# A change to a kernel

A Trainium2 kernel in Tile for eight cores. Each change is traced through the code before it is run; then its result is given, and at the end why.

## The reference

~~~python
import jax, jax.numpy as jnp
from jax import lax
import numpy as np
D_MODEL = 2048
BATCH = 1
SEQ = 256
DEPTH = 1
N_MIXERS = 2
N_A_LAYERS = (DEPTH + N_MIXERS - 1) // N_MIXERS
N_B_LAYERS = DEPTH // N_MIXERS
HGRN_EXPAND = 128
HGRN_HEADS = D_MODEL // HGRN_EXPAND
HGRN_KEY_DIM = HGRN_HEADS * HGRN_EXPAND
HGRN_HEAD_V = D_MODEL // HGRN_HEADS
CHUNK = 64
CONV_WIDTH = 3
FFN_DIM = 5632
EPS = 1e-6
kernel_name = "bidir_hgrn2_shortconv_convffn_hybrid"
def rmsnorm(x, w):
    x32 = x.astype(jnp.float32)
    y = x32 * lax.rsqrt(jnp.mean(x32 * x32, axis=-1, keepdims=True) + EPS)
    return (y * w.astype(jnp.float32)).astype(x.dtype)
def dwconv3(z, w):
    L = z.shape[1]
    zp = jnp.pad(z, ((0, 0), (1, 1), (0, 0)))
    return w[0] * zp[:, :L] + w[1] * zp[:, 1:L + 1] + w[2] * zp[:, 2:]
def chunked_gated_recurrence(q, k, log_f, v):
    N, H, L, K = q.shape
    V = v.shape[-1]
    n_chunks = L // CHUNK
    def to_chunks(t):
        return t.reshape(N, H, n_chunks, CHUNK, t.shape[-1]).transpose(2, 0, 1, 3, 4)
    causal_in_chunk = jnp.tril(jnp.ones((CHUNK, CHUNK), dtype=bool))[:, :, None]
    def step(S, inp):
        qi, ki, gi, vi = inp
        b = jnp.cumsum(gi, axis=2)
        inter = jnp.einsum('nhtk,nhkv->nhtv', qi * jnp.exp(b), S)
        diff = b[:, :, :, None, :] - b[:, :, None, :, :]
        decay = jnp.exp(jnp.where(causal_in_chunk, diff, -jnp.inf))
        scores = jnp.einsum('nhtk,nhsk,nhtsk->nhts', qi, ki, decay)
        intra = jnp.einsum('nhts,nhsv->nhtv', scores, vi)
        b_last = b[:, :, -1]
        k_dec = ki * jnp.exp(b_last[:, :, None, :] - b)
        S_new = jnp.exp(b_last)[..., None] * S + jnp.einsum('nhck,nhcv->nhkv', k_dec, vi)
        return S_new, inter + intra
    S0 = jnp.zeros((N, H, K, V), jnp.float32)
    _, o = lax.scan(step, S0, (to_chunks(q), to_chunks(k), to_chunks(log_f), to_chunks(v)))
    return o.transpose(1, 2, 0, 3, 4).reshape(N, H, L, V)
def hgrn2_mixer(h, w_in, w_out, g_norm_w, lb_fwd, lb_bwd):
    B_, L, _ = h.shape
    K, D = HGRN_KEY_DIM, D_MODEL
    u = h @ w_in
    q, f_f, f_b, v, g = jnp.split(u, [K, 2 * K, 3 * K, 3 * K + D], axis=-1)
    q = jax.nn.silu(q)
    def gates(f_raw, lb):
        f = lb + (1.0 - lb) * jax.nn.sigmoid(f_raw.astype(jnp.float32))
        return 1.0 - f, jnp.log(f)
    k_f, lf_f = gates(f_f, lb_fwd)
    k_b, lf_b = gates(f_b, lb_bwd)
    def heads(t, d):
        return t.reshape(t.shape[0], L, HGRN_HEADS, d).transpose(0, 2, 1, 3).astype(jnp.float32)
    rev = lambda t: t[:, ::-1]
    qs = heads(jnp.concatenate([q, rev(q)], axis=0), HGRN_EXPAND)
    ks = heads(jnp.concatenate([k_f, rev(k_b)], axis=0), HGRN_EXPAND)
    ls = heads(jnp.concatenate([lf_f, rev(lf_b)], axis=0), HGRN_EXPAND)
    vs = heads(jnp.concatenate([v, rev(v)], axis=0), HGRN_HEAD_V)
    o = chunked_gated_recurrence(qs, ks, ls, vs)
    o = o[:B_] + o[B_:, :, ::-1]
    o = o.transpose(0, 2, 1, 3)
    gh = g.reshape(B_, L, HGRN_HEADS, HGRN_HEAD_V)
    o = rmsnorm(o, g_norm_w) * jax.nn.silu(gh.astype(jnp.float32))
    return o.reshape(B_, L, D).astype(h.dtype) @ w_out
def short_conv_mixer(h, w_in, w_conv, w_out):
    u = h @ w_in
    gate_b, gate_c, x_in = jnp.split(u, 3, axis=-1)
    z = dwconv3(gate_c * x_in, w_conv)
    return (gate_b * z) @ w_out
def conv_ffn(h, w_in, w_conv, w_out):
    up = dwconv3(h @ w_in, w_conv)
    gate, val = jnp.split(up, 2, axis=-1)
    return (jax.nn.silu(gate) * val) @ w_out
def setup_float32(seed: int = 0) -> dict:
    key = jax.random.key(0)
    ks = jax.random.split(key, 16)
    D, K, F = D_MODEL, HGRN_KEY_DIM, FFN_DIM
    nrm = lambda k, shape, scale: jax.random.normal(k, shape, jnp.float32) * scale
    return {
        "x": nrm(ks[0], (BATCH, SEQ, D), 1.0),
        "hgrn_w_in": nrm(ks[1], (N_A_LAYERS, D, 3 * K + 2 * D), D ** -0.5),
        "hgrn_w_out": nrm(ks[2], (N_A_LAYERS, D, D), D ** -0.5),
        "hgrn_gnorm": 1.0 + nrm(ks[3], (N_A_LAYERS, HGRN_HEAD_V), 0.02),
        "hgrn_lower_bounds": nrm(ks[4], (2, N_A_LAYERS, K), 1.0),
        "sconv_w_in": nrm(ks[5], (N_B_LAYERS, D, 3 * D), D ** -0.5),
        "sconv_w_conv": nrm(ks[6], (N_B_LAYERS, CONV_WIDTH, D), CONV_WIDTH ** -0.5),
        "sconv_w_out": nrm(ks[7], (N_B_LAYERS, D, D), D ** -0.5),
        "ffn_w_in": nrm(ks[8], (DEPTH, D, 2 * F), D ** -0.5),
        "ffn_w_conv": nrm(ks[9], (DEPTH, CONV_WIDTH, 2 * F), CONV_WIDTH ** -0.5),
        "ffn_w_out": nrm(ks[10], (DEPTH, F, D), F ** -0.5),
        "norm_pre_mix": 1.0 + nrm(ks[11], (DEPTH, D), 0.02),
        "norm_post_mix": 1.0 + nrm(ks[12], (DEPTH, D), 0.02),
        "norm_pre_ffn": 1.0 + nrm(ks[13], (DEPTH, D), 0.02),
        "norm_post_ffn": 1.0 + nrm(ks[14], (DEPTH, D), 0.02),
    }
def reference_float32(x, hgrn_w_in, hgrn_w_out, hgrn_gnorm, hgrn_lower_bounds,
              sconv_w_in, sconv_w_conv, sconv_w_out,
              ffn_w_in, ffn_w_conv, ffn_w_out,
              norm_pre_mix, norm_post_mix, norm_pre_ffn, norm_post_ffn):
    lb = jnp.cumsum(jax.nn.softmax(hgrn_lower_bounds.astype(jnp.float32), axis=1), axis=1)
    lb = lb - lb[:, :1]
    for i in range(DEPTH):
        j = i // N_MIXERS
        h = rmsnorm(x, norm_pre_mix[i])
        if i % N_MIXERS == 0:
            m = hgrn2_mixer(h, hgrn_w_in[j], hgrn_w_out[j], hgrn_gnorm[j], lb[0, j], lb[1, j])
        else:
            m = short_conv_mixer(h, sconv_w_in[j], sconv_w_conv[j], sconv_w_out[j])
        x = x + rmsnorm(m, norm_post_mix[i])
        h = rmsnorm(x, norm_pre_ffn[i])
        x = x + rmsnorm(conv_ffn(h, ffn_w_in[i], ffn_w_conv[i], ffn_w_out[i]), norm_post_ffn[i])
    return x
_drawn_inputs = setup_float32
def setup_float32(seed=0):
    import zlib
    import numpy as np
    out = dict(_drawn_inputs(seed))
    spreads = {}
    factors = {'hgrn_gnorm': 3.392, 'norm_post_mix': 3.532, 'norm_pre_ffn': 3.352, 'norm_post_ffn': 4.829}
    for name, (base, spread) in spreads.items():
        noise = np.random.default_rng([zlib.crc32(name.encode()), seed]).standard_normal(out[name].shape)
        drawn = base * np.exp(spread * noise) if base else spread * noise
        out[name] = __import__('jax').numpy.asarray(drawn.astype(out[name].dtype))
    for name, factor in factors.items():
        out[name] = (out[name] * factor).astype(out[name].dtype)
    return out
def setup_inputs():
    return {k: jnp.asarray(v).astype(jnp.bfloat16) for k, v in setup_float32(0).items()}
def reference(**inputs):
    out = reference_float32(**{k: v.astype(jnp.float32) for k, v in inputs.items()})
    return jax.tree.map(lambda v: v.astype(jnp.bfloat16), out)
~~~

## The kernel

This version passes the check below. Parts that the changes do not touch are left out, as marked.

~~~python
import dataclasses
import ml_dtypes
import numpy as np
import concourse.bass as bass
import concourse.tile as tile
from concourse import mybir
BF = mybir.dt.bfloat16
F32 = mybir.dt.float32
AF = mybir.ActivationFunctionType
ALU = mybir.AluOpType
AX = mybir.AxisListType
GROUPS = [list(range(8))]
D = 2048
SEQ = 256
FFN = 5632
FL = FFN // 8
# ... lines 17 to 31 left out
def _segment_table():
    t = np.arange(128)
    out = np.zeros((128, 9, 128), np.float32)
    def fill(slot, h, parity):
        for col in range(128):
            blk = col // h
            lo, hi = blk * h, blk * h + h
            odd = (blk % 2) if parity is None else parity
            out[(t >= lo) & (t <= col) if odd else (t > col) & (t < hi), slot, col] = 1.0
    for slot, lvl in LEVELS:
        fill(slot, 1 << lvl, None)
    fill(4, 128, 0)
    fill(8, 128, 1)
    return out.reshape(128, -1).astype(ml_dtypes.bfloat16)
def _block_masks():
    m = np.zeros((128, 5, 32), np.float32)
    full = np.zeros((128, 128), np.float32)
    for p in range(128):
        s = p % 32
        for lvl in range(5):
            h = 1 << lvl
            for t in range(32):
# ... lines 54 to 56 left out
                if t_odd != s_odd:
                    m[p, lvl, t] = 1.0
# ... lines 59 to 69 left out
def kernel(tc: tile.TileContext, ins: dict, outs: list) -> None:
# ... lines 71 to 76 left out
    x2d = ins["x"][0]
    w_in = ins["hgrn_w_in"][0]
    w_out = ins["hgrn_w_out"][0]
    f_in = ins["ffn_w_in"][0]
    f_out = ins["ffn_w_out"][0]
    f_cv = ins["ffn_w_conv"][0]
    mult, add = ALU.mult, ALU.add
    sync_edge = mybir.DependencyInfo(mybir.DependencyClass.Sync, mybir.DependencyReason.DATA)
    with (
        tc.tile_pool(name="const", bufs=1) as cst,
        tc.tile_pool(name="keep", bufs=1) as kp,
        tc.psum_pool(name="banks", bufs=1) as pp,
    ):
# ... lines 90 to 99 left out
        rowsC = cst.tile([6, FL], BF, name="rowsC")
# ... lines 101 to 118 left out
        wO1 = kp.tile([128, 16, 256], BF, name="wO1")
        wFA = kp.tile([128, 16, 2, 384], BF, name="wFA")
        wFB = kp.tile([128, 16, 2, 320], BF, name="wFB")
        wFm = kp.tile([128, 16, 2, 64], BF, name="wFm")
        wG = kp.tile([128, 8, 5, 256], BF, name="wG")
        wG2 = kp.tile([128, 4, 256], BF, name="wG2")
        malls = [kp.tile([128, 8, (T + 1) // 2 * 2], F32, name=f"mall{hf}") for hf, (_, T) in enumerate(HALVES)]
        stalls = [kp.tile([128, 8, 8], F32, name=f"stall{hf}") for hf in range(2)]
        msts = [kp.tile([128, 2, 4], F32, name=f"mst{hf}") for hf in range(2)]
        mms = [kp.tile([128, (T + 1) // 2 * 2], F32, name=f"mm{hf}") for hf, (_, T) in enumerate(HALVES)]
        sps = [kp.tile([128, 2, 4, T], BF, name=f"sp{hf}") for hf, (_, T) in enumerate(HALVES)]
        yall = [kp.tile([128, 8, SEQ], BF, name=f"yall{i}") for i in range(2)]
        def rsqrt(dst, src, scale=1.0):
            nc.scalar.activation(dst, src, AF.Ln, scale=scale, bias=epst[0 : src.shape[0], :])
            return nc.scalar.activation(dst, dst, AF.Exp, scale=-0.5)
        xv = x2d.rearrange("(g p) d -> p g d", p=128)
        wv = w_in.rearrange("(c p) (s n) -> p c s n", p=128, s=5)
        def stat_mm(pst, hf, ct, ks, first):
            t0, T = HALVES[hf]
            nj = NJ[hf]
            for j in range(2):
                lo = 0 if j == 0 else T - nj
                for k in ks:
                    nc.tensor.matmul(pst[0:nj, j, k : k + 1], sps[hf][:, ct, k, lo : lo + nj], (mean2 if k == 1 else mean1)[:], start=first and j == 0 and k == ks[0], stop=ct == 1, skip_group_check=True)
        def ffw(c, j):
            if j < 10:
                w, k = (wFA, j % 5) if j % 5 < 3 else (wFB, j % 5 - 3)
                return w[:, c, j // 5, k * 128 : k * 128 + 128]
            return wFm[:, c].rearrange("p s n -> p (s n)")
        def pair(jj):
            return (jj, jj + 5) if jj < 5 else (10,)
        T0 = HALVES[0][1]
        def input_term(cs):
            for c in cs:
# ... lines 153 to 165 stand in the diff
            load_x(nc.scalar, 0, 1)
            load_x(nc.scalar, 1, 1)
            load_x(nc.scalar, 2, 2)
            tc.keep_in_program_order(nc.scalar.preload_act_table_set("natural_log_exp_and_others"))
            nc.sync.dma_start(rowsA[:], ins["norm_pre_mix"][0].rearrange("(c p) -> c p", p=128))
            nc.sync.dma_start(ident[:], idn_c[:, :])
            pid = nc.sync.partition_id()
            for i in range(4):
                for s in range(2):
                    load_w(wA[:, 4 * i : 4 * i + 4, s], 1 + s, i)
                if i < 2:
                    load_x(nc.sync, 2 * i + 4, 2)
            nc.sync.dma_start(segt[:, 0], seg_c[:, :].rearrange("p (b c) -> p b c", b=9))
            for i in range(4):
# ... lines 180 to 201 stand in the diff
            for m in mms + msts:
                nc.gpsimd.memset(m[:], 0.0)
            nc.gpsimd.memset(mean1[:], 1.0 / D)
            nc.gpsimd.memset(mean2[:], 2.0 / D)
            nc.gpsimd.memset(onesb[:], 1.0)
            nc.gpsimd.memset(onesf[:], 1.0)
            pidg = nc.gpsimd.partition_id()
            nc.gpsimd.dma_start(rowsB[0:16, :], ins["norm_pre_ffn"][0].rearrange("(c p) -> c p", p=128))
            nc.gpsimd.dma_start(rowsB[16:18, :], ins["norm_post_mix"][0].rearrange("(c p) -> c p", p=128))
            nc.gpsimd.dma_start(rowsB[18:20, :], ins["norm_pre_ffn"][0].rearrange("(c p) -> c p", p=128)[bass.ds(pidg * 2, 2), :])
            nc.gpsimd.dma_start(rowsB[20:21, :], ins["hgrn_gnorm"][:, :])
            nc.gpsimd.dma_start(rowsC[:], f_cv.rearrange("t (s n) -> (t s) n", s=2)[:, bass.ds(pidg * FL, FL)])
            nc.gpsimd.dma_start(nwb[:], ins["norm_post_ffn"][0].partition_broadcast(128))
            nc.gpsimd.dma_start(par[:], par_c[bass.ds(pidg, 1), :, :].rearrange("o p k -> (o p) k"))
            def pick(ap, h, odd):
                return ap.rearrange("p d (b two h) -> p d b two h", two=2, h=h)[:, :, :, odd, :]
            for slot, lvl in LEVELS + ((4, 7), (8, 7)):
                h = 1 << lvl
                for odd in range(2):
                    if h == 128:
                        if odd != (slot == 8):
                            continue
                        a, b, c = segt[:, 1, slot], segt[:, 0, slot], ident[:]
                    else:
                        a, b, c = (pick(v, h, odd)[:, 0] for v in (segt[:, 1, slot : slot + 1], segt[:, 0, slot : slot + 1], ident[:].unsqueeze(1)))
                    nc.gpsimd.tensor_tensor(a, b, c, ALU.subtract if odd else add)
            xw0 = s1.tile([128, 16, SEQ], BF, name="xw0")
            junk = s1.tile([128, 128], BF, name="junk")
            ssq0 = cst.tile([128, 2], F32, name="ssq0")
            r0 = cst.tile([128, 2], F32, name="r0")
# ... lines 232 to 237 left out
            qr = s1.tile([128, 2, 256], BF, name="qr")
            vs = wBf[:, 0:512].rearrange("p (g n) -> p g n", g=2)
            Gt = wBf[:, 512:1024].rearrange("p (g n) -> p g n", g=2)
            S = [s1.tile([128, 3, 256], BF, name=f"S{i}") for i in range(2)]
            kd = s1.tile([128, 2, 256], BF, name="kd")
            AT = wBf[:, 1024:2048].rearrange("p (a b c) -> p a b c", a=2, b=2)
            spread = [s1.tile([128, 2, 4, 32], BF, name=f"spread{i}") for i in range(2)]
            comp = s1.tile([128, 2, 2, 32], BF, name="comp")
            yr = [s1.tile([128, 2, 128], BF, name=f"yr{i}") for i in range(2)]
            ysb = [s1.tile([128, SEQ], BF, name=f"ysb{i}") for i in range(2)]
            with tc.tile_pool(name="tmp", bufs=2) as tp:
# ... lines 249 to 254 left out
                for c2 in range(8):
                    pt = bank(TR, [128, 2, 256], BF, "pt")
                    for cc in range(2):
                        for g in range(2):
                            c = 2 * c2 + cc
                            nc.tensor.transpose(pt[:, cc, g * 128 : g * 128 + 128], xr[g][:, c * 128 : c * 128 + 128], ident[:])
                    nc.vector.tensor_copy(xT[:, 2 * c2 : 2 * c2 + 2, :], pt[:])
                    for cc in range(2):
                        c = 2 * c2 + cc
                        nc.vector.tensor_scalar(xw0[:, c, :], xT[:, c, :], colsA[:, c : c + 1], None, mult)
                pr1 = bank(TR, [128, 22], BF, "pr1")
# ... lines 266 to 272 stand in the diff
                for c in range(16):
                    for g in range(2):
                        nc.tensor.matmul(pf[g][:], xw0[:, c, g * 128 : g * 128 + 128], wA[:, c].rearrange("p s n -> p (s n)"), start=c == 0, stop=c == 15)
                nc.vector.tensor_mul(w12[:], colsB[:, 16:18], colsB[:, 18:20])
                for c in range(16):
                    nc.vector.tensor_scalar(xT[:, c, :], xT[:, c, :], colsB[:, c : c + 1], None, mult)
                pr2 = bank(TR, [128, 7, 8], BF, "pr2")
                for j in range(7):
                    lo = j * 128 if j < 6 else 576
                    n = min(128, FL - lo)
                    nc.tensor.transpose(pr2[0:n, j, 0:6], rowsC[:, lo : lo + n], ident[0:6, 0:6])
# ... lines 284 to 286 left out
                es = {}
                def proj(dst, w, lo, hi):
                    for i in range(lo, hi):
                        c, g = i // 2, i % 2
                        nc.tensor.matmul(dst[:, g, :], xw0[:, c, g * 128 : g * 128 + 128], w(c), start=i == 0, stop=c == 15, skip_group_check=True)
                def work():
                    for i in range(32):
                        nc.tensor.matmul(pg[:, i % 2, :], xw0[:, i // 2, (i % 2) * 128 : (i % 2) * 128 + 128], wC[:, i // 2, 1, :], start=i == 0, stop=i // 2 == 15, skip_group_check=True)
                        yield 2
                    for hd in range(2):
                        pv = bank(2 - hd, [128, 2, 128], F32, f"pv{hd}")
# ... lines 298 to 305 stand in the diff
                    n = min(n, left[0])
                    left[0] -= n
                    if not it:
                        it.append(work())
                    while n > 0:
                        n -= next(it[0])
                def silu_a(key, ps):
                    for g in range(2):
                        k = 2048 + 256 * (2 * "qg".index(key) + g)
                        e = scr[:, k : k + 256]
                        es[key, g] = e
                        nc.scalar.activation(e, ps[:, g, :], AF.Exp, scale=nr0[:, g : g + 1])
                        nc.vector.tensor_scalar(e, e, BIG, 1.0, ALU.min, add)
                def silu_b(key):
                    for g in range(2):
                        nc.scalar.activation(es[key, g], es[key, g], AF.Ln)
                def silu_c(key, ps, dst):
# ... lines 323 to 334 stand in the diff
                        for g in range(2):
                            nc.tensor.transpose(pk[:, 1 - d, g * 128 : g * 128 + 128], kr[:, g, d * 256 + hd * 128 : d * 256 + hd * 128 + 128], ident[:])
                    nc.vector.tensor_copy(S[hd][:, 0:3:2, :], pk[:])
                    nc.gpsimd.tensor_add(kd[:, hd, :], S[hd][:, 0, :], S[hd][:, 2, :])
                def queries(hd):
                    pqt = bank(TR, [128, 256], BF, "pqt")
                    for g in range(2):
# ... lines 342 to 371 stand in the diff
                    nc.vector.tensor_mul(prod[:], pc[:], mskt[:, 0:160].rearrange("p (l t) -> p l t", t=32).unsqueeze(1).to_broadcast([128, 2, 5, 32]))
                    with nc.allow_low_precision("masked terms, one per row"):
# ... lines 374 to 393 stand in the diff
                    af = AT[:, hd].rearrange("p a b -> p (a b)")
                    nc.scalar.copy(af[:, 128:384], paf[:, 128:384])
                    ad = af.rearrange("p (a b) -> p a b", b=128)[:, 0:4:3, :]
                    pd_ = paf.rearrange("p (a b) -> p a b", b=128)[:, 0:4:3, :]
                    nc.vector.tensor_mul(ad, pd_, mskt[:, 160:288].unsqueeze(1).to_broadcast([128, 2, 128]))
                    nc.vector.tensor_add(ad, ad, spread[hd][:].rearrange("p g j t -> p g (j t)"))
                def heads_out(hd, sg):
                    for g in range(2):
                        nc.tensor.matmul(po[hd][:, g, :], AT[:, hd, sg, g * 128 : g * 128 + 128], vs[:, sg, hd * 128 : hd * 128 + 128], start=g + sg == 0, stop=sg == 1, skip_group_check=True)
                def head_scale(hd):
                    so = tp.tile([128, 2], F32, name="so", tag="so")
                    for g in range(2):
                        nc.scalar.activation(junk[:, 0:128], po[hd][:, g, :], AF.Square, scale=128**-0.5, accum_out=so[:, g : g + 1])
# ... lines 407 to 414 left out
                def send_y(hd, py):
# ... lines 416 to 418 left out
                    with tc.collective(replica_groups=GROUPS, shared_outs=[yall[hd][:]], sems=1, stream=f"y{hd}") as cc:
                        inc = cc.remote_dma_broadcast_einops(yall[hd][:], ysb[hd][:], remote_sem=cc.sems[0], repeat="R p t -> S p R t")
                        cc.wait_inc(cc.sems[0], inc, acquire=[yall[hd][:]])
                ET = mybir.EngineType
                with tc.manual_schedule(engines={ET.PE, ET.Activation, ET.DVE}):
                    pq = bank(3, [128, 2, 256], F32, "pq")
                    ev = [scr[:, 512 * g : 512 * g + 512] for g in range(2)]
                    uv = [scr[:, 1024 + 512 * g : 1536 + 512 * g] for g in range(2)]
                    for g in range(2):
                        nc.scalar.activation(ev[g], pf[g][:], AF.Exp, scale=nr0[:, g : g + 1])
                        nc.vector.tensor_scalar(uv[g], ev[g], BIG, 1.0, ALU.min, add)
                    for g in range(2):
                        nc.scalar.activation(uv[g], uv[g], AF.Ln)
                        nc.vector.tensor_copy(L[:, g, :], uv[g])
                    for g in range(2):
                        nc.scalar.activation(uv[g], uv[g], AF.Exp, scale=-1.0)
# ... lines 435 to 488 stand in the diff
                        nc.gpsimd.tensor_mul(Gt[:, g, :], Gt[:, g, :], es["g", g])
                    for hf, (t0, T) in enumerate(HALVES):
                        nj = NJ[hf]
                        pst = bank(TR, [128, 2, 4], F32, "pst")
# ... lines 493 to 505 stand in the diff
                    for sg in range(2):
                        heads_out(1, sg)
                    head_scale(1)
                    pb0 = bank(5, [128, 2, 136], F32, "pb0")
                    input_term(range(0, 4))
                    py1 = turned(1)
                    send_y(1, py1)
        with (
            tc.tile_pool(name="stage2", bufs=1) as s2,
            tc.tile_pool(name="tmp2", bufs=2) as tp,
        ):
# ... lines 517 to 519 left out
            for hf, (t0, T) in enumerate(HALVES):
                acts.append(s2.tile([128, 6, 128], BF, name=f"act{hf}"))
                aalls.append(s2.tile([128, 8, 6, 128], BF, name=f"aall{hf}"))
            if True:
                mws = [s2.tile([128, 2, T], BF, name=f"mw{hf}") for hf, (_, T) in enumerate(HALVES)]
# ... lines 525 to 534 left out
                def wout(head, hf, ct):
                    t0, T = HALVES[hf]
                    for r in range(8):
                        nc.tensor.matmul(pms[hf][ct][:, 0:T], wO1[:, 2 * r + head, ct * 128 : ct * 128 + 128], yall[head][:, r, t0 : t0 + T], start=head + r == 0, stop=head == 1 and r == 7, skip_group_check=True)
                def payload(hf):
                    t0, T = HALVES[hf]
                    for ct in range(2):
# ... lines 542 to 544 left out
                        else:
                            nc.scalar.mul(msg, pms[hf][ct][:, 0:T], w12[:, ct : ct + 1])
                    with tc.collective(replica_groups=GROUPS, shared_outs=[malls[hf][:]], sems=1, stream=f"m{hf}") as cc:
                        inc = cc.remote_dma_broadcast_einops(malls[hf][:], mms[hf][:], remote_sem=cc.sems[0], repeat="R p t -> S p R t")
                        cc.wait_inc(cc.sems[0], inc, acquire=[malls[hf][:]])
                def post(hf):
                    t0, T = HALVES[hf]
                    sp, mw = sps[hf], mws[hf]
                    for ct in (1, 0):
# ... lines 554 to 556 left out
                        else:
                            nc.scalar.mul(mw[:, ct, :], pms[hf][ct][:, 0:T], wp)
                        nc.scalar.activation(sp[:, ct, 0, :], pms[hf][ct][:, 0:T], AF.Square)
# ... lines 560 to 562 left out
                def share(hf):
# ... lines 564 to 569 left out
                    with tc.collective(replica_groups=GROUPS, shared_outs=[stalls[hf][:]], sems=1, stream=f"s{hf}") as cc:
                        inc = cc.remote_dma_broadcast_einops(stalls[hf][:], mst[:].rearrange("p j k -> p (j k)"), remote_sem=cc.sems[0], repeat="R p t -> S p R t")
# ... lines 572 to 574 left out
                for hf, (t0, T) in enumerate(HALVES):
                    st_.append(s2.tile([65, 2, 4], F32, name=f"st{hf}"))
                    rr_.append(s2.tile([65, 2, 2], F32, name=f"rr{hf}"))
                    dg1_.append(s2.tile([65, 2, 65], BF, name=f"dg1{hf}"))
                    dg2_.append(s2.tile([65, 2, 65], F32, name=f"dg2{hf}"))
                    r1b_.append(s2.tile([128, T], BF, name=f"r1b{hf}"))
                    r2s.append(s2.tile([128, T], F32, name=f"r2{hf}"))
                    h2s.append(s2.tile([128, 16, T], BF, name=f"h2{hf}"))
# ... lines 583 to 591 left out
                def norm_a2(hf):
# ... lines 593 to 599 left out
                    for j in range(2):
                        lo = 0 if j == 0 else T - nj
                        nc.tensor.matmul(pb[:, lo : lo + nj], onesb[0:nj, :], dg1[0:nj, j, 0:nj], start=True, stop=True, skip_group_check=True)
# ... lines 603 to 617 left out
                def norm_c(hf):
# ... lines 619 to 624 left out
                    for j in range(2):
                        lo = 0 if j == 0 else T - nj
                        nc.tensor.matmul(pb[:, lo : lo + nj], onesf[0:nj, :], dg2[0:nj, j, 0:nj], start=True, stop=True, skip_group_check=True)
                    nc.scalar.copy(r2s[hf][:], pb[:])
                def mixed(i):
                    nc.scalar.copy(wFm[:, 4 * i : 4 * i + 4], wFB[:, 4 * i : 4 * i + 4, :, 256:320])
                def tap(j, t):
                    return cols2[:, j % 5, 2 * t + j // 5 : 2 * t + j // 5 + 1] if j < 10 else colsm[:, t : t + 1]
                def glue(hf, jj):
# ... lines 634 to 637 left out
                    for i, j in enumerate(js):
                        for t in range(2):
                            nc.scalar.mul(cv[t][:, i, :], z[:, j, a0 + t : a0 + t + 128], tap(j, t))
# ... lines 641 to 651 left out
                def send(hf, j0, j1):
                    a, al = acts[hf], aalls[hf]
                    with tc.collective(replica_groups=GROUPS, shared_outs=[al[:, :, j0:j1, :]], sems=1, stream=f"a{hf}{j0}") as cc:
                        inc = cc.remote_dma_broadcast_einops(al[:, :, j0:j1, :], a[:, j0:j1, :], remote_sem=cc.sems[0], repeat="R p j t -> S p R j t")
# ... lines 656 to 661 left out
                def up(hf, jj):
                    T = HALVES[hf][1]
                    pz = bank(ZB, [128, 2, 136], F32, "pz")
                    for i, j in enumerate(pair(jj)):
                        for c in range(16):
                            nc.tensor.matmul(pz[:, i, 0:T], ffw(c, j), h2s[hf][:, c, :], start=c + i == 0, stop=c == 15, skip_group_check=True)
                    scale_rows(hf, jj, pz)
                    glue(hf, jj)
                with tc.manual_schedule(engines={ET.PE, ET.Activation, ET.DVE}):
                    pa0 = bank(3, [128, 2, 136], F32, "pa0")
# ... lines 672 to 689 left out
                    for c in range(16):
                        for i, j in enumerate(pair(0)):
                            nc.tensor.matmul(pa0[:, i, 0:T0], ffw(c, j), mview(malls[0][:], 0)[:, c // 2, c % 2, :], start=c + i == 0, stop=c == 15, skip_group_check=True)
# ... lines 693 to 695 left out
                    def part(cs):
                        for c in cs:
                            for k in range(2):
                                for i, j in enumerate(pair(1 + k)):
                                    nc.tensor.matmul(pz[k][:, i, 0:T0], ffw(c, j), h2s[0][:, c, :], start=c + i == 0, stop=c == 15, skip_group_check=True)
# ... lines 701 to 715 left out
                    nc.vector.tensor_mul(za[:], pa0[:, :, 0:T0], r1b_[0][:].unsqueeze(1).to_broadcast(row))
                    nc.vector.tensor_add(za[:], za[:], b0[:])
                    nc.vector.tensor_mul(z[:, 0:6:5, 1 : 1 + T0], za[:], r2s[0][:].unsqueeze(1).to_broadcast(row))
                    norm_c(1)
                    for k in range(2):
                        piece(1, 2 * k, 2)
# ... lines 722 to 731 stand in the diff
                for jj in range(3, 6):
                    up(0, jj)
                send(0, 3, 6)
                x1r = s2.tile([128, 2, 256], BF, name="x1r")
                x1all = s2.tile([128, 8, 2, 256], BF, name="x1all")
# ... lines 737 to 741 left out
                with tc.collective(replica_groups=GROUPS, shared_outs=[x1all[:]], sems=1, stream="x1") as cc:
                    inc = cc.remote_dma_broadcast_einops(x1all[:], x1r[:], remote_sem=cc.sems[0], repeat="R p g t -> S p R g t")
# ... lines 744 to 759 left out
                def down(hf, n, pf2, js):
                    al = aalls[hf]
                    cs = slice(128 * n, 128 * n + 128)
                    for j in js:
                        for r in range(8 if j < 5 else 4):
                            if j < 5:
                                nc.tensor.matmul(pf2[:], al[:, r, j, :], wG[:, r, j, cs], start=j + r == 0, stop=False)
                            else:
                                nc.tensor.matmul(pf2[:], a5s[hf][:, r, :], wG2[:, r, cs], start=False, stop=r == 3)
                def power(hf, n, pf2):
# ... lines 770 to 773 left out
                    nc.scalar.activation(jk[:], pf2[:], AF.Square, scale=D**-0.5, accum_out=msg[:, 64:65])
                    nc.vector.tensor_mul(msg[:, 0:64].bitcast(BF), pf2[:], nwb[:, cs])
                    with tc.collective(replica_groups=GROUPS, shared_outs=[fin], sems=1, stream=f"f{hf}{n}") as cc:
                        inc = cc.remote_dma_broadcast_einops(fin, msg[:], remote_sem=cc.sems[0], repeat="R p t -> S p R t")
                        cc.wait_inc(cc.sems[0], inc, acquire=[fin])
                def first_sum(hf):
                    fs = nc.vector.tensor_reduce(bias[hf][:], fins[hf][:, 0, :, 64:65].rearrange("p r o -> p (r o)"), AX.X, add)
                    nc.vector.tensor_scalar(bias[hf][:], bias[hf][:], EPS, None, add)
                    for o in outs0 if hf else ():
                        tc.add_manual_dep(o.ins, fs.ins.name, sync_edge, reason="exchange first")
                def finish(hf):
# ... lines 785 to 787 left out
                    nc.scalar.activation(r3[:], r3[:], AF.Exp, scale=-0.5)
                    ob = tp.tile([128, 8, 256], BF, name="ob", tag="ob")
                    def scaled(eng, lo, hi):
                        eng(ob[:, lo:hi, :].rearrange("p r (n t) -> p n r t", n=2), fins[hf][:, :, lo:hi, 0:64].bitcast(BF), r3[:])
                    vmul = lambda o, i, sc: nc.vector.tensor_scalar(o, i, sc, None, mult)
                    scaled(nc.scalar.mul, 7, 8)
                    scaled(nc.scalar.mul, 5, 7)
                    nc.gpsimd.tensor_add(ob[:, 7, :], ob[:, 7, :], x1all[:, 7, hf, :])
                    for lo, hi in ((0, 3), (3, 5)):
                        scaled(vmul, lo, hi)
                        nc.vector.tensor_add(ob[:, lo:hi, :], ob[:, lo:hi, :], x1all[:, lo:hi, hf, :])
                        outs0.append(nc.sync.dma_start(ov[:, hf, lo:hi, :], ob[:, lo:hi, :]))
                    nc.vector.tensor_add(ob[:, 5:7, :], ob[:, 5:7, :], x1all[:, 5:7, hf, :])
                    outs0.append(nc.sync.dma_start(ov[:, hf, 5:8, :], ob[:, 5:8, :]))
# ... lines 802 to 818 left out
~~~

## The check

Each version is built for the chip and then run in the instruction-level simulator with its race detector on. The run must end, and the outputs must be finite and agree with the reference within bounds. A version can fail by a data race, a semaphore race, a deadlock, NaN or inf, wrong values, a read of memory that it has not written, or a refusal by the build. The simulator fills memory that was never written with NaN and refuses most reads of bytes that still belong to an earlier tile. Tile gives a tile its slot at its first write; tiles of one tag take their slots in the order in which the code first writes them, while other ready work may be reordered; a deadlock over slots is found when the kernel is built. The race detector takes semaphore waits and drains, with what follows from them, as order. Queue order serves between TensorE's matmuls and transposes, except in the row-tile case below; on another engine it does not order a compute instruction's write after an earlier compute instruction's read, whatever the distance. It also counts as data races, when nothing orders them, two engines on one PSUM bank and 32-partition quadrant, reads included; two matmuls from different row tiles of one tiling mode into one bank and quadrant; and two Pool instructions in which different Q7 cores both read or both write the same 16 partitions, the cores being counted from each operand's start partition. A wait on an engine's compute instruction covers its earlier compute instructions. Most reads of SBUF or PSUM bytes last written under another tensor's name are refused, padding included.

## Change 1, to the kernel above

~~~diff
--- before.py
+++ after.py
@@ -153,13 +153,14 @@
                 for i, j in enumerate(pair(0)):
                     nc.tensor.matmul(pb0[:, i, 0:T0], ffw(c, j), xT[:, c, 0:T0], start=c + i == 0, stop=c == 15, skip_group_check=True)
         with tc.tile_pool(name="stage1", bufs=1) as s1:
-            E = [s1.tile([128, 3, 9, 256], BF, name=f"E{i}") for i in range(2)]
-            xr = [E[1][:, g, 0:8, :].rearrange("p a b -> p (a b)") for g in range(2)]
+            E = [[s1.tile([128, 3, n, 256], BF, name=f"E{i}{p}") for p, n in enumerate((4, 5))] for i in range(2)]
             wA = s1.tile([128, 16, 2, 256], BF, name="wA")
             wB = s1.tile([128, 16, 256], BF, name="wB")
             wC = s1.tile([128, 16, 2, 256], BF, name="wC")
+            wCf = wC[:].rearrange("p c s n -> p (c s n)").rearrange("p (a g n) -> p a g n", a=2, g=2)
+            xr = [wCf[:, 0, g, :] for g in range(2)]
             def load_x(eng, lo, n):
-                eng.dma_start(E[1][:, 0:2, lo : lo + n, :].rearrange("p g a b -> p g (a b)"), xv[:, :, lo * 256 : (lo + n) * 256])
+                eng.dma_start(wCf[:, 0, :, lo * 256 : (lo + n) * 256], xv[:, :, lo * 256 : (lo + n) * 256])
             def load_w(dst, s, i):
                 nc.sync.dma_start(dst, wv[:, 4 * i : 4 * i + 4, s, bass.ds(pid * 256, 256)])
             nc.vector.memset(zero[:], 0.0)
@@ -180,22 +181,6 @@
                 load_w(wB[:, 4 * i : 4 * i + 4], 0, i)
             nc.sync.dma_start(xo[:], xv[:, :, bass.ds(pid * 256, 256)])
             nc.sync.dma_start(mskt[:], msk_c[:, :])
-            for s in (1, 0):
-                for i in range(4):
-                    load_w(wC[:, 4 * i : 4 * i + 4, s], 3 + s, i)
-            for i in range(4):
-                nc.sync.dma_start(wO1[:, 4 * i : 4 * i + 4], w_out.rearrange("(c p) n -> p c n", p=128)[:, 4 * i : 4 * i + 4])
-            fv = f_in.rearrange("(c p) (s n) -> p c s n", p=128, s=2)
-            wfd = []
-            for w, off, n in ((wFA, 0, 384), (wFB, 384, 320)):
-                for i in range(16):
-                    wfd.append(nc.sync.dma_start(w[:, i], fv[:, i, :, bass.ds(pid * FL + off, n)]))
-            for r in range(8):
-                wfd.append(nc.sync.dma_start(wG[:, r], f_out[r * FL : r * FL + 640, :].rearrange("(j p) n -> p j n", p=128)))
-            for i in range(2):
-                wfd.append(nc.sync.dma_start(wG2[64 * i : 64 * i + 64], f_out.rearrange("(r a q) n -> a q r n", a=2, q=FL)[i, 640:704]))
-            for i in range(16, len(wfd)):
-                tc.add_manual_dep(wfd[i].ins, wfd[i - 4 if i < 32 else i - 3].ins.name, sync_edge, reason="short queue")
             def hold(i, ins):
                 tc.add_manual_dep(wfd[i].ins, ins.ins.name, sync_edge, reason="exchange first")
             nc.gpsimd.memset(epst[:], EPS)
@@ -266,7 +251,23 @@
                 nc.tensor.transpose(pr1[:, 0:21], rowsB[:], ident[0:21, 0:21])
                 nc.vector.tensor_copy(colsB[:], pr1[:, 0:21])
                 for g in range(2):
-                    nc.scalar.activation(E[0][:, g, 0:8, :].rearrange("p a b -> p (a b)"), xr[g], AF.Square, accum_out=ssq0[:, g : g + 1])
+                    nc.scalar.activation(wCf[:, 1, g, :], xr[g], AF.Square, accum_out=ssq0[:, g : g + 1])
+                for s in (1, 0):
+                    for i in range(4):
+                        load_w(wC[:, 4 * i : 4 * i + 4, s], 3 + s, i)
+                for i in range(4):
+                    nc.sync.dma_start(wO1[:, 4 * i : 4 * i + 4], w_out.rearrange("(c p) n -> p c n", p=128)[:, 4 * i : 4 * i + 4])
+                fv = f_in.rearrange("(c p) (s n) -> p c s n", p=128, s=2)
+                wfd = []
+                for w, off, n in ((wFA, 0, 384), (wFB, 384, 320)):
+                    for i in range(16):
+                        wfd.append(nc.sync.dma_start(w[:, i], fv[:, i, :, bass.ds(pid * FL + off, n)]))
+                for r in range(8):
+                    wfd.append(nc.sync.dma_start(wG[:, r], f_out[r * FL : r * FL + 640, :].rearrange("(j p) n -> p j n", p=128)))
+                for i in range(2):
+                    wfd.append(nc.sync.dma_start(wG2[64 * i : 64 * i + 64], f_out.rearrange("(r a q) n -> a q r n", a=2, q=FL)[i, 640:704]))
+                for i in range(16, len(wfd)):
+                    tc.add_manual_dep(wfd[i].ins, wfd[i - 4 if i < 32 else i - 3].ins.name, sync_edge, reason="short queue")
                 rsqrt(r0[:], ssq0[:], 1.0 / D)
                 nc.vector.tensor_scalar(nr0[:], r0[:], -1.0, None, mult)
                 pf = [bank(1 + g, [128, 512], F32, f"pf{g}") for g in range(2)]
@@ -298,8 +299,9 @@
                         for g in range(2):
                             for c in range(16):
                                 nc.tensor.matmul(pv[:, g, :], xw0[:, c, g * 128 : g * 128 + 128], wC[:, c, 0, hd * 128 : hd * 128 + 128], start=g + c == 0, stop=c == 15, skip_group_check=True)
-                                if c == 15:
-                                    nc.scalar.mul(vs[:, g, hd * 128 : hd * 128 + 128], pv[:, g, :], r0[:, g : g + 1])
+                                if c + g == 16:
+                                    for k in range(2):
+                                        nc.scalar.mul(vs[:, k, hd * 128 : hd * 128 + 128], pv[:, k, :], r0[:, k : k + 1])
                                 yield 1
                 left = [128]
                 def fill(n, it=[]):
@@ -323,12 +325,14 @@
                     for g in range(2):
                         nc.scalar.activation(es[key, g], es[key, g], AF.Exp, scale=-1.0)
                         nc.vector.scalar_tensor_tensor(dst[:, g, :], ps[:, g, :], r0[:, g : g + 1], es[key, g], mult, mult)
+                def Ev(hd, slot):
+                    return E[hd][slot > 3][:, :, slot - 4 * (slot > 3), :]
                 def decay(hd, i):
                     part, d, g = i // 4, i // 2 % 2, i % 2
                     lo = 4 * part + (g if part else 0)
                     pd = bank(DB, [128, 4, 128], F32, "pd")
                     nc.tensor.matmul(pd[:], L[:, g, d * 256 + hd * 128 : d * 256 + hd * 128 + 128], segt[:, d, lo : lo + 4, :], start=True, stop=True)
-                    nc.scalar.activation(E[hd][:, 2 - 2 * d, lo : lo + 4, g * 128 : g * 128 + 128], pd[:], AF.Exp, scale=-1.0)
+                    nc.scalar.activation(E[hd][lo > 3][:, 2 - 2 * d, lo - 4 * (lo > 3) : lo + 4 - 4 * (lo > 3), g * 128 : g * 128 + 128], pd[:], AF.Exp, scale=-1.0)
                 def keys(hd):
                     pk = bank(TR, [128, 2, 256], BF, "pk")
                     for d in range(2):
@@ -342,30 +346,28 @@
                         nc.tensor.transpose(pqt[:, g * 128 : g * 128 + 128], qr[:, g, hd * 128 : hd * 128 + 128], ident[:])
                     nc.vector.tensor_copy(S[hd][:, 1, :], pqt[:])
                 def fold(hd, part):
-                    Eh = E[hd]
                     for slot, lvl in LEVELS[0:4] if part == 0 else LEVELS[4:]:
                         h = 1 << lvl
                         eng = nc.gpsimd if slot in (6, 7) else nc.vector
                         for odd in range(2):
                             o = slice(odd, odd + 2) if h < 32 else slice(0, 3, 2)
-                            eng.tensor_mul(pick(Eh[:, o, slot, :], h, odd), pick(Eh[:, 0:3:2, slot, :], h, odd), pick(S[hd][:, 1 - odd : 3 - odd, :], h, odd))
+                            eng.tensor_mul(pick(Ev(hd, slot)[:, o, :], h, odd), pick(Ev(hd, slot)[:, 0:3:2, :], h, odd), pick(S[hd][:, 1 - odd : 3 - odd, :], h, odd))
                     if part:
                         for slot, odd in ((4, 0), (8, 1)):
                             c = odd * 128
-                            nc.vector.tensor_mul(Eh[:, 0:3:2, slot, c : c + 128], Eh[:, 0:3:2, slot, c : c + 128], S[hd][:, 1 - odd : 3 - odd, c : c + 128])
+                            nc.vector.tensor_mul(Ev(hd, slot)[:, 0:3:2, c : c + 128], Ev(hd, slot)[:, 0:3:2, c : c + 128], S[hd][:, 1 - odd : 3 - odd, c : c + 128])
                 def near(hd):
-                    Eh = E[hd]
                     pc = bank(4 + hd, [128, 2, 5, 32], F32, "pc")
                     for g in range(2):
                         for j in range(4):
                             o = g * 128 + j * 32
                             for lvl, slot in enumerate((0, 1, 2, 3, 5)):
-                                v = Eh[:, 0, slot, o : o + 32].rearrange("p (b two h) -> p b two h", two=2, h=1 << lvl)
-                                step = 2 * 9 * 256
+                                v = Ev(hd, slot)[:, 0, o : o + 32].rearrange("p (b two h) -> p b two h", two=2, h=1 << lvl)
+                                step = 2 * 256 * (4 if slot < 4 else 5)
                                 ap = [list(d) for d in v.ap]
                                 ap[2][0] += step
                                 v = dataclasses.replace(v, ap=ap)
-                                nc.tensor.matmul(pc[32 * j : 32 * j + 32, g, lvl, :], Eh[:, 1, slot, o : o + 32], v, start=True, stop=True, skip_group_check=True, tile_position=(0, 32 * j))
+                                nc.tensor.matmul(pc[32 * j : 32 * j + 32, g, lvl, :], Ev(hd, slot)[:, 1, o : o + 32], v, start=True, stop=True, skip_group_check=True, tile_position=(0, 32 * j))
                     return pc
                 def near_sum(hd, pc):
                     prod = tp.tile([128, 2, 5, 32], BF, name="prod", tag="prod")
@@ -374,20 +376,19 @@
                         nc.vector.tensor_reduce(comp[:, hd], prod[:].rearrange("p g l t -> p g t l"), AX.X, add)
                     nc.vector.tensor_mul(spread[hd][:], comp[:, hd].unsqueeze(2).to_broadcast([128, 2, 4, 32]), mskt[:, 288:416].rearrange("p (j t) -> p j t", j=4).unsqueeze(1).to_broadcast([128, 2, 4, 32]))
                 def far(hd):
-                    Eh = E[hd]
                     pa = bank(3 * (1 - hd), [128, 2, 256], F32, "pa")
                     for g in range(2):
                         o = g * 128
                         nc.tensor.matmul(pa[:, g, o : o + 128], kd[:, hd, o : o + 128], S[hd][:, 1, o : o + 128], start=True, stop=True, skip_group_check=True)
-                    nc.tensor.matmul(pa[:, 0, 128:256], Eh[:, 2, 4, 0:128], Eh[:, 2, 8, 128:256], start=True, stop=True, skip_group_check=True)
-                    nc.tensor.matmul(pa[:, 1, 0:128], Eh[:, 0, 8, 128:256], Eh[:, 0, 4, 0:128], start=True, stop=True, skip_group_check=True)
+                    nc.tensor.matmul(pa[:, 0, 128:256], Ev(hd, 4)[:, 2, 0:128], Ev(hd, 8)[:, 2, 128:256], start=True, stop=True, skip_group_check=True)
+                    nc.tensor.matmul(pa[:, 1, 0:128], Ev(hd, 8)[:, 0, 128:256], Ev(hd, 4)[:, 0, 0:128], start=True, stop=True, skip_group_check=True)
                     for slot, h in ((7, 64), (6, 32)):
                         for g in range(2):
                             for lo in range(0, 128, 2 * h):
                                 hi = lo + h
                                 o = g * 128
-                                nc.tensor.matmul(pa[lo:hi, g, o + hi : o + hi + h], Eh[:, 2, slot, o + lo : o + hi], Eh[:, 2, slot, o + hi : o + hi + h], start=True, stop=True, skip_group_check=True, tile_position=(0, lo))
-                                nc.tensor.matmul(pa[hi : hi + h, g, o + lo : o + hi], Eh[:, 0, slot, o + hi : o + hi + h], Eh[:, 0, slot, o + lo : o + hi], start=True, stop=True, skip_group_check=True, tile_position=(0, hi))
+                                nc.tensor.matmul(pa[lo:hi, g, o + hi : o + hi + h], Ev(hd, slot)[:, 2, o + lo : o + hi], Ev(hd, slot)[:, 2, o + hi : o + hi + h], start=True, stop=True, skip_group_check=True, tile_position=(0, lo))
+                                nc.tensor.matmul(pa[hi : hi + h, g, o + lo : o + hi], Ev(hd, slot)[:, 0, o + hi : o + hi + h], Ev(hd, slot)[:, 0, o + lo : o + hi], start=True, stop=True, skip_group_check=True, tile_position=(0, hi))
                     return pa
                 def far_sum(hd, pa):
                     paf = pa[:].rearrange("p a b -> p (a b)")
@@ -435,54 +436,53 @@
                         nc.vector.scalar_tensor_tensor(kr[:, g, :], ev[g], BIG, uv[g], ALU.min, mult)
                     wq = lambda c: wB[:, c, :]
                     pg = bank(0, [128, 2, 256], F32, "pg")
-                    proj(pq, wq, 0, 20)
+                    proj(pq, wq, 0, 19)
                     decay(0, 0)
                     decay(0, 1)
-                    proj(pq, wq, 20, 32)
-                    silu_a("q", pq)
+                    decay(0, 2)
                     pxo = bank(TR, [128, 2, 256], BF, "pxo")
                     for ct in range(2):
                         for g in range(2):
                             nc.tensor.transpose(pxo[:, ct, g * 128 : g * 128 + 128], xo[:, g, ct * 128 : ct * 128 + 128], ident[:])
                     nc.vector.tensor_copy(xoT[:], pxo[:])
-                    decay(0, 2)
+                    proj(pq, wq, 19, 26)
+                    decay(0, 3)
+                    for hd in range(2):
+                        keys(hd)
+                    proj(pq, wq, 26, 32)
+                    silu_a("q", pq)
                     silu_b("q")
-                    keys(0)
-                    keys(1)
+                    fill(2)
+                    decay(0, 4)
                     silu_c("q", pq, qr)
-                    decay(0, 3)
-                    for i in range(4, 6):
+                    for i in range(5, 7):
                         fill(6)
                         decay(0, i)
-                    fill(4)
+                    fill(6)
                     for hd in range(2):
                         queries(hd)
-                    decay(0, 6)
-                    fill(4)
                     decay(0, 7)
                     fold(0, 0)
                     fold(0, 1)
                     for i in range(8):
-                        fill(4)
+                        fill(6)
                         decay(1, i)
                         if i == 3:
                             fold(1, 0)
                     for hf, (t0, T) in enumerate(HALVES):
                         nc.gpsimd.tensor_mul(sps[hf][:, :, 3, :], xoT[:, :, t0 : t0 + T], xoT[:, :, t0 : t0 + T])
-                    fill(64 - 128 + left[0])
+                    pc0 = near(0)
+                    near_sum(0, pc0)
+                    fold(1, 1)
                     silu_a("g", pg)
+                    silu_b("g")
+                    pa0 = far(0)
+                    fill(22)
+                    for g in range(2):
+                        nc.scalar.activation(es["g", g], es["g", g], AF.Exp, scale=-1.0)
+                    far_sum(0, pa0)
                     for g in range(2):
                         nc.scalar.mul(Gt[:, g, :], pg[:, g, :], r0[:, g : g + 1])
-                    silu_b("g")
-                    for g in range(2):
-                        nc.scalar.activation(es["g", g], es["g", g], AF.Exp, scale=-1.0)
-                    pc0 = near(0)
-                    fill(16)
-                    pa0 = far(0)
-                    fold(1, 1)
-                    near_sum(0, pc0)
-                    fill(16)
-                    far_sum(0, pa0)
                     pc1 = near(1)
                     near_sum(1, pc1)
                     for g in range(2):
@@ -493,13 +493,12 @@
                         for ct in range(2):
                             stat_mm(pst, hf, ct, (3,), ct == 0)
                         nc.vector.tensor_copy(msts[hf][0:nj, :, 3], pst[0:nj, :, 3])
-                    fill(16)
+                    fill(left[0])
                     pa1 = far(1)
                     po = [bank(4 - hd, [128, 2, 128], F32, "po") for hd in range(2)]
                     for sg in range(2):
                         heads_out(0, sg)
                     head_scale(0)
-                    fill(left[0])
                     far_sum(1, pa1)
                     py0 = turned(0)
                     send_y(0, py0)
@@ -722,10 +721,10 @@
                         scale_rows(0, 1 + k, pz[k])
                     for k in range(2, 4):
                         piece(1, 2 * k, 2)
+                    for i in range(4):
+                        mixed(i)
                 for jj in range(3):
                     glue(0, jj)
-                for i in range(4):
-                    mixed(i)
                 resid(0)
                 resid(1)
                 send(0, 0, 3)
~~~

### Trace

1. Hunks in order.
 - `E` becomes four tiles, `E{i}{p}`, with 4 and 5 slots. `xr` and `load_x` move from `E[1]` into `wC`, through `wCf`.
 - The block of `wC`, `wO1`, `wFA`, `wFB`, `wG` and `wG2` loads leaves its old place and reappears after the Square loop. The Square output goes to `wCf[:, 1, g, :]`.
 - In `work()`, both `vs` scalings follow the condition `c + g == 16`.
 - `Ev` is new, and `fold`, `near` and `far` index through it; `decay` indexes `E[hd][lo > 3]` directly.
 - The manual schedule is reordered: `proj` splits at 19 and 26, and keys, silu, near, far and fill move.
 - `mixed` moves into the second manual schedule.

2. Size and view. One old `E` took 3·9·256·2 = 13824 B per partition. The new pair takes 6144 + 7680 = 13824 B, so there is no growth. `wC` holds 16·2·256 = 8192 elements per partition, and `wCf` is 2·2·2048 = 8192. Half a=0 covers c 0..7 and half a=1 covers c 8..15, each with both s.

3. Are all bytes of `xr` written before they are read? `load_x` runs with (0,1), (1,1), (2,2) on scalar and (4,2), (6,2) on sync, giving columns 0..255, 256..511, 512..1023, 1024..1535 and 1536..2047 for both g. That is complete, and it is written under the name `wC`, which is also the name read. The view keeps partitions in dim 0, and the DMA sides are both [128, 2, n·256].

4. Can a weight load overwrite x too early? `load_w(wC[:, 4 * i : 4 * i + 4, s], ...)` for i=0,1 covers a=0, and for i=2,3 covers a=1. The readers of a=0 are `nc.tensor.transpose(pt[:, cc, ...], xr[g][...])` in the c2 loop and the two Squares. The writers of a=1 are the Squares. All of these now stand earlier in the code than the loads, so Tile records write-after-read and write-after-write edges and emits waits for the DMAs. The Trainium skill's DMA page says that a wait on an issuing sequencer comes before dispatch, so such a wait holds the load back. The load order within SP does not have to carry this. Lines 249 to 254 stand before the loads too. Closed.

5. Can that wait close a cycle? SP can now stall at the `wC` loads until the Squares and transposes that touch their bytes finish. They need `ident`, all x pieces and `bank(TR, ...)` evacuated by DVE. `ident` and the sync x pieces precede the stall on SP. `segt`, `wA`, `wB`, `xo` and `mskt` do too. The first PE reader of `wC` is `fill(2)`, after the transposes on PE. No cycle is seen.

6. Names: `wfd` is a local read by `hold` as a closure, so it must exist at the call, not at the definition. The calls are in left-out lines; those left-out lines that stand between the definition of `hold` and the new place are lines 232 to 237 and 249 to 254, and holds are against exchanges, whose sends come later. `pid` is set before the block.

7. `decay` indices. For i=0..3, lo=0, giving tile 0 slots 0:4. For i=4 (part 1, d=0, g=0), lo=4, giving tile 1 slots 0:4. For i=7 (d=1, g=1), lo=5, giving tile 1 slots 1:5. So slot 4 has only g=0 columns and slot 8 only g=1 columns. `fold` and `far` use slot 4 at columns 0:128 and slot 8 at 128:256. Nothing unwritten is read.

8. The hand-built pattern in `near`: `step = 2 * 256 * (4 if slot < 4 else 5)`. The plane stride is 1024 elements in tile 0 and 1280 in tile 1, and plane 0 to plane 2 is 2048 or 2560, which matches. For slot 5, v starts at 256 + o, and adding 2560 keeps it within 3840. The `two` dimension is index 2 of [partition, b, two, h]. Plane 1 comes from `fold`: odd=0 writes planes 0 and 1, odd=1 writes planes 1 and 2. All positions are covered. The step stays inside the partition row, as an operand's later dims must.

9. `vs`: c + g == 16 is met only at c=15, g=1, since c never reaches 16. Both halves of `pv` are then complete, and both k are written. `vs` aliases `wBf`; its first write falls at unit 96, after `proj` has finished with `wB`. The scaling no longer interleaves with g=1 matmuls in the bank.

10. Units of `fill`. `fill(2)` gives 2; i=5,6 bring 14; `fill(6)` brings 20; eight times 6 brings 68. Is `pg` finished at `silu_a("g", pg)`? It takes 32·2 = 64 units, so yes, with 4 units of `pv0` issued. `fill(22)` reaches 90, and `fill(left[0])` takes 38 and ends at 128 exactly. `heads_out(0, sg)` comes after it, so `vs` is complete for both heads.

11. Split `proj`: 0..19, 19..26, 26..32, with one start at i=0 and stop at c=15 for i=30, 31. The intervening work sits in DB and TR, not bank 3. `silu_a("q", pq)` follows 32.

12. Bank handover. Bank 3: `pq` is last read in `silu_c`, then `pa0`, last read in `far_sum(0, pa0)`, then `po[1]`. Bank 0: `pg` is last read by the `Gt` scaling, then `pa1`. Bank 4: `pc0`, then `po[0]`. Bank 5: `pc1`, then `pb0`. Banks 2 and 1: `pf`, read before `proj`, then in bank 2 `pv0`, and in bank 1 some `pd` tiles of `decay` and after them `pv1`. Each last reader precedes the next first write in the code order.

13. Do the three ordered engines block each other? PE reaches `keys` after `pxo`; DVE copies `pxo` and then each `pk`, in that order. `kr` is produced before. ACT runs four decay exponentials before the q exponentials, which need only the earlier `proj`. `near(0)` needs both folds of head 0, and these come first on DVE. `fold(1, 1)` follows all eight `decay(1, i)`. Planes 0 and 2 of `S` come from `keys`, plane 1 from `queries`, both before `fold`. No wait points forward.

14. `es["g", g]` receives exp, +1, Ln, then Exp with scale -1 after `fill(22)`; the Pool product with `Gt` is later still. Values are unchanged.

15. `mixed` on ACT now sits in program order and needs `wFB`. Could a hold tie `wFB` to a send after the block? The hold calls are left out; the printed chain only ties each load to earlier loads. No printed line shows a forward edge.

16. Forecast: nothing found fails. The riskiest new access is the `wC` load over x, closed by the loads standing after the Squares and transposes so that tracked waits apply. The remaining doubt is the unseen hold lines. A pass is expected.

Verdict before the run: it passes the check (chance of passing: 86 in 100).

### Result

The version passed the check.

## Why change 1 passed

A near version gave wrong values:

~~~text
AssertionError: relative error 1.393182e+00 > 2e-2
assert 1.3931820293737691 < 0.02
~~~

From that version to this one:

~~~diff
--- before.py
+++ after.py
@@ -182,20 +182,4 @@
             nc.sync.dma_start(xo[:], xv[:, :, bass.ds(pid * 256, 256)])
             nc.sync.dma_start(mskt[:], msk_c[:, :])
-            for s in (1, 0):
-                for i in range(4):
-                    load_w(wC[:, 4 * i : 4 * i + 4, s], 3 + s, i)
-            for i in range(4):
-                nc.sync.dma_start(wO1[:, 4 * i : 4 * i + 4], w_out.rearrange("(c p) n -> p c n", p=128)[:, 4 * i : 4 * i + 4])
-            fv = f_in.rearrange("(c p) (s n) -> p c s n", p=128, s=2)
-            wfd = []
-            for w, off, n in ((wFA, 0, 384), (wFB, 384, 320)):
-                for i in range(16):
-                    wfd.append(nc.sync.dma_start(w[:, i], fv[:, i, :, bass.ds(pid * FL + off, n)]))
-            for r in range(8):
-                wfd.append(nc.sync.dma_start(wG[:, r], f_out[r * FL : r * FL + 640, :].rearrange("(j p) n -> p j n", p=128)))
-            for i in range(2):
-                wfd.append(nc.sync.dma_start(wG2[64 * i : 64 * i + 64], f_out.rearrange("(r a q) n -> a q r n", a=2, q=FL)[i, 640:704]))
-            for i in range(16, len(wfd)):
-                tc.add_manual_dep(wfd[i].ins, wfd[i - 4 if i < 32 else i - 3].ins.name, sync_edge, reason="short queue")
             def hold(i, ins):
                 tc.add_manual_dep(wfd[i].ins, ins.ins.name, sync_edge, reason="exchange first")
@@ -269,4 +253,20 @@
                 for g in range(2):
                     nc.scalar.activation(wCf[:, 1, g, :], xr[g], AF.Square, accum_out=ssq0[:, g : g + 1])
+                for s in (1, 0):
+                    for i in range(4):
+                        load_w(wC[:, 4 * i : 4 * i + 4, s], 3 + s, i)
+                for i in range(4):
+                    nc.sync.dma_start(wO1[:, 4 * i : 4 * i + 4], w_out.rearrange("(c p) n -> p c n", p=128)[:, 4 * i : 4 * i + 4])
+                fv = f_in.rearrange("(c p) (s n) -> p c s n", p=128, s=2)
+                wfd = []
+                for w, off, n in ((wFA, 0, 384), (wFB, 384, 320)):
+                    for i in range(16):
+                        wfd.append(nc.sync.dma_start(w[:, i], fv[:, i, :, bass.ds(pid * FL + off, n)]))
+                for r in range(8):
+                    wfd.append(nc.sync.dma_start(wG[:, r], f_out[r * FL : r * FL + 640, :].rearrange("(j p) n -> p j n", p=128)))
+                for i in range(2):
+                    wfd.append(nc.sync.dma_start(wG2[64 * i : 64 * i + 64], f_out.rearrange("(r a q) n -> a q r n", a=2, q=FL)[i, 640:704]))
+                for i in range(16, len(wfd)):
+                    tc.add_manual_dep(wfd[i].ins, wfd[i - 4 if i < 32 else i - 3].ins.name, sync_edge, reason="short queue")
                 rsqrt(r0[:], ssq0[:], 1.0 / D)
                 nc.vector.tensor_scalar(nr0[:], r0[:], -1.0, None, mult)
~~~

The change parks x in `wC`, the buffer that the gate and value weights fill later. The place most easily broken is therefore the order between the readers of `xr` and the `load_w(wC[...], 3 + s, i)` loads.

In this version those loads stand after the transposes out of `xr[g]` and after both `AF.Square` activations into `wCf[:, 1, g, :]`. Tile derives its read and write dependencies from the order in which the code issues accesses, so each load waits for the x readers and for the Square output that it overwrites.

The near version differs only in the place of that block. There the `wC` loads stood before the transposes and Squares in the code. The traced program then meant: load x into half a=0, overwrite it with weights, and transpose and square the contents of `wC`. Every access was ordered and every byte written, so no race and no unwritten read was reported. `xT`, `xw0` and `ssq0` were built from weights, and the Square output also replaced the weights in half a=1. The result was a relative error of 1.393182e+00 against a bound of 2e-2.

The rule comes from the code and from Tile's dependency tracking, and the message agrees: finite wrong values.

On a chip. No chip run of this version is shown, and a pass in the simulator leaves that open.

The trace in hindsight. Step 4 decided it: it set the transposes and Squares before the moved loads and took the waits from that order. Step 7 says "slot 8 only g=1 columns", which is true. For i=5 and i=7, lo is 5 and four slots are written, 5 to 8, at g=1 columns, which is right; for i=4 and i=6 the slots are 4 to 7, at g=0 columns, so the step stands. Step 9 says "its first write falls at unit 96"; the 64 `pg` units and 32 `pv0` matmuls make 96, so that stands too. Steps 6 and 15 rested on left-out `hold` calls, and step 4 on left-out lines 249 to 254; the pass settles these for the simulator.

To carry over. When a buffer is given an earlier tenant under the same tile name, check that the later tenant's loads stand after every reader and scratch write of the first in the code, since Tile orders by code position and wrong placement gives finite wrong values without a race report.
